# A change to a kernel

A Trainium2 kernel in raw Bass. Each change is traced through the code before it is run; then its result is given, and at the end why.

## The inputs

From the reference program:

~~~python
D_MODEL = 1024
BATCH = 1
SEQ = 1024
DEPTH = 2
DEC_BATCH = 1
DEC_SEQ = 32
PAST_LEN = 256
CHUNK = 64
Q_BLOCK = 128
N_A_LAYERS = DEPTH // 2
N_B_LAYERS = DEPTH - N_A_LAYERS
ALPHA = (2.0 * DEPTH) ** 0.25
BETA = (8.0 * DEPTH) ** -0.25
LN_EPS = 1e-5
RMS_EPS = 1e-6
GDN_HEADS = 8
GDN_DK = 128
GDN_DV = 128
GDN_CONV = 4
GDN_QK = GDN_HEADS * GDN_DK
GDN_V = GDN_HEADS * GDN_DV
GDN_CONV_CH = 2 * GDN_QK + GDN_V
GDN_PROJ = 2 * GDN_QK + 2 * GDN_V + 2 * GDN_HEADS
MLA_HEADS = 8
MLA_NOPE = 128
MLA_ROPE = 64
MLA_V = 128
MLA_KV_LORA = 256
MLA_Q_LORA = 384
ROPE_THETA = 10000.0
MLA_SCALE = (MLA_NOPE + MLA_ROPE) ** -0.5
D_FF = 2816
FFN_CONV = 3
kernel_name = 'hybrid_gdn_mla_streaming_step'
~~~

The reference program's inputs, by name, type and shape:

~~~text
x_prompt: float32 [1, 1024, 1024]
x_sample: float32 [1, 32, 1024]
c_prompt: float32 [1, 1024]
c_sample: float32 [1, 1024]
state_gdn: float32 [1, 1, 8, 128, 128]
state_gdn_conv: float32 [1, 1, 3, 3072]
state_ffn_conv: float32 [1, 2, 2, 5632]
cache_ckv: float32 [1, 256, 256]
cache_kpe: float32 [1, 256, 64]
ada_w: float32 [4, 1024, 3072]
ada_b: float32 [4, 3072]
ln_g: float32 [4, 1024]
ln_b: float32 [4, 1024]
gdn_w_in: float32 [1, 1024, 4112]
gdn_conv_w: float32 [1, 4, 3072]
gdn_a_log: float32 [1, 8]
gdn_dt_bias: float32 [1, 8]
gdn_norm_g: float32 [1, 128]
gdn_w_out: float32 [1, 1024, 1024]
kv_w_down: float32 [1024, 320]
kv_norm_g: float32 [256]
kv_w_up: float32 [256, 2048]
mla_w_dq: float32 [1, 1024, 384]
mla_q_norm_g: float32 [1, 384]
mla_w_uq: float32 [1, 384, 1536]
mla_w_out: float32 [1, 1024, 1024]
ffn_w_in: float32 [2, 1024, 5632]
ffn_b_in: float32 [2, 5632]
ffn_conv_w: float32 [2, 3, 5632]
ffn_conv_b: float32 [2, 5632]
ffn_w_down: float32 [2, 2816, 1024]
~~~

## The kernel

This version passes the check below. Parts that the changes do not touch are left out, as marked.

~~~python
import math
from contextlib import ExitStack
import concourse.bass as bass
from concourse import mybir
D = 1024
KB = D // 128
SEQ, DEC, PAST = 1024, 32, 256
GAP = 4
SAM = SEQ + GAP
T = SAM + DEC
CHS = [(0, 354), (354, 354), (708, 352)]
NCH = len(CHS)
CW = 354
# ... lines 14 to 16 left out
QKVB = 24
ZB = 8
FB = 22
GC, FC = 4, 3
DEPTH = 2
ALPHA = (2.0 * DEPTH) ** 0.25
LN_EPS, RMS_EPS = 1e-5, 1e-6
NSUB = 4
ADAM = 24
SLAB = 1024
# ... lines 27 to 39 left out
P_ADAB = 0
P_LNG = P_ADAB + NSUB * ADAM
# ... lines 42 to 51 left out
NPAR = P_DTB + 8
# ... lines 53 to 62 left out
def constants():
    import numpy as np
    j = np.arange(128)[:, None]
    i = np.arange(128)[None, :]
    same = (j // CHUNK) == (i // CHUNK)
    c = np.zeros((NCST, 128, 128), np.float32)
    c[C_ID] = np.eye(128)
    c[C_ONE] = 1.0
    c[C_CUM] = same & (j <= i)
    c[C_SAME] = same
    c[C_IND0] = (j < CHUNK) & (i >= 0)
    c[C_IND1] = (j >= CHUNK) & (i >= 0)
    c[C_SELC] = (i % 8 == i // 8) & (i < 64) & (j >= 0)
    half = ROPE // 2
    c[C_ROT] = np.where(j == i + half, -1.0, 0.0) * ((i % ROPE) < half) + np.where(j == i - half, 1.0, 0.0) * ((i % ROPE) >= half)
    c[C_NEG] = np.where(same & (j <= i), 0.0, NEG)
    for n, s in enumerate((1,) + LEVELS):
        c[C_MASK + n] = ((i // s) % 2 == 1) & (j // s == i // s - 1)
    return np.ascontiguousarray(c.transpose(1, 0, 2))
def tables():
    import numpy as np
    pos = np.concatenate([np.arange(SEQ), np.zeros(GAP), PAST + np.arange(DEC)]).astype(np.float32)
    inv = (1.0 / (np.float32(THETA) ** (np.arange(0, ROPE, 2, dtype=np.float32) / np.float32(ROPE)))).astype(np.float32)
    ang = (pos[None, :] * np.tile(inv, 4)[:, None]).astype(np.float32)
    cs = np.stack([np.cos(ang), np.sin(ang)], 1).astype(np.float32)
    rows = np.zeros((8, 8, 128), np.float32)
    rows[np.arange(8), np.arange(8)] = 1.0
    m = np.zeros((1, 2, 128), np.float32)
# ... lines 91 to 97 stand in the diff
    ctx = ExitStack()
    with ctx:
        here = [(nc.sbuf_base + 31) // 32 * 32]
        def at(name, shape, dt, offset=None):
            n = 4
            for s in shape[1:]:
                n *= s
            n = (n + 31) // 32 * 32
# ... lines 106 to 108 left out
            return nc.alloc_sbuf_tensor_at(name, shape, dt, offset=o), o + n
        def sb(name, shape, dt=fp32):
            return at(name, shape, dt)[0]
        sems = {}
        def sem(name):
            sems[name] = ctx.enter_context(nc.semaphore(name))
            return sems[name]
        X = sb("X", [128, KB, T])
        RAW = sb("RAW", [128, 2, SLAB])
        WH = [sb(f"WH{n}", [128, SLAB], f32r) for n in range(2)]
        WL = [sb(f"WL{n}", [128, SLAB], f32r) for n in range(2)]
        PAR = sb("PAR", [128, NPAR])
        CST = sb("CST", [128, NCST, 128])
# ... lines 122 to 127 stand in the diff
        HL_AT = here[0]
        HL = sb("HL", [128, KB, T], f32r)
        FREE = here[0]
        ident = CST[:, C_ID, :]
        def r32(n):
            return (n + 31) // 32 * 32
        def phase_memory(start, names):
            out, o = [], start
            for name, shape, dt in names:
                t, o = at(name, shape, dt, o)
                out.append(t)
# ... lines 139 to 149 stand in the diff
        W8 = [128, HEADS, 128]
        OUTT, = phase_memory(HH_AT, [("OUTT", [128, KB, T], fp32)])
        (QKV, QN, KN, KBT, VB, KBE, KD, QE, KNT, QET, GAM, UU, TT, PP, WT, VN, SP0, SD, SS0, AQ, KQ,
         SSQ, RSQ, EXPO, GTT, SMS, AL, EE, EGL, BG, BETAG) = phase_memory(HL_AT, [
            ("QKV", [128, QKVB, 128], fp32)] + [(n, W8, fp32) for n in (
                "QN", "KN", "KBT", "VB", "KBE", "KD", "QE", "KNT", "QET", "GAM", "UU", "TT", "PP", "WT", "VN", "SP0", "SD", "SS0")]
            + [("AQ", [128, HEADS, 2, 128], fp32), ("KQ", [128, HEADS, 2, 128], fp32),
# ... lines 157 to 159 left out
        KQ_AT = HL_AT + 4 * 128 * (QKVB + 18 * HEADS + 2 * HEADS)
        AM = phase_memory(KQ_AT, [("AM0", W8, fp32), ("AM1", W8, fp32)])
        SQ = phase_memory(HL_AT + 4 * 128 * (QKVB + 11 * HEADS), [("SQ0", W8, fp32), ("SQ1", W8, fp32)])
        GX, = phase_memory(HL_AT + 4 * 128 * QKVB, [("GX", [128, 4, GT + 1, HEADS], fp32)])
        ZL, SQC, OG, RS8, ROWS = phase_memory(FREE, [
            ("ZL", [128, 2, T], fp32), ("SQC", [128, 2, T], fp32), ("OG", [128, 2, T], fp32),
            ("RS8", [8, T], fp32), ("ROWS", [8, 8, 128], fp32)])
        LN_AT = FREE + 4 * KB * CW
        SQL, RST = phase_memory((LN_AT + 31) // 32 * 32, [("SQL", [128, KB, CW], fp32), ("RST", [128, CW], fp32)])
        (UF, CF, FT, FH, FL, PSF, TLF) = phase_memory(FREE, [
# ... lines 170 to 173 left out
        CKH, CKL, KPE, QLH, QLL, COSN = phase_memory(LAT_AT, [
            ("CKH", [128, LB, KPAD], f32r), ("CKL", [128, LB, KPAD], f32r), ("KPE", [128, KEYS], fp32),
            ("QLH", [128, QB, T], f32r), ("QLL", [128, QB, T], f32r), ("COSN", [128, 2, T], fp32)])
        CKF, = phase_memory(LAT_AT + 4 * LB * KPAD, [("CKF", [128, LB, KPAD], fp32)])
        QLF, = phase_memory(LAT_AT + 8 * LB * KPAD + r32(4 * KEYS) + r32(4 * QB * T), [("QLF", [128, QB, T], fp32)])
        QPE, QT, KT, VT, PR0, PR1, PT, OH0, OH1, SMX, MSK, QPC = phase_memory(HH_AT, [
# ... lines 180 to 182 left out
        PR, OH = [PR0, PR1], [OH0, OH1]
        OL, = phase_memory(FREE, [("OL", [128, 2, T], fp32)])
        SQM, RSM = phase_memory(FREE, [("SQM", [128, 2, 3, CW], fp32), ("RSM", [128, 2, CW], fp32)])
        PS = ctx.enter_context(nc.psum_tensor("PS", [128, 8, 512], fp32))
        B_ADA = 6
        scr = nc.dram_tensor("scr", (QKVB + ZB, 128, T), fp32, kind="Internal").ap()
        x_ld, par_ld, c_ld = sem("x_ld"), sem("par_ld"), sem("c_ld")
# ... lines 190 to 196 stand in the diff
        x_scaled = sem("x_scaled")
        tmp_rdy, hh_rdy, hl_rdy = sem("tmp_rdy"), sem("hh_rdy"), sem("hl_rdy")
        vec_ch, act_ch, pool_ch = sem("vec_ch"), sem("act_ch"), sem("pool_ch")
        ini = sem("ini")
        out_done = sem("out_done")
        up_done, up_ev = sem("up_done"), sem("up_ev")
        pst_rdy, conv_done, v_done, v_st = sem("pst_rdy"), sem("conv_done"), sem("v_done"), [sem("v_st0"), sem("v_st1")]
        tail_rdy = sem("tail_rdy")
        pool_step, pe_step = sem("pool_step"), sem("pe_step")
        z_ld = [sem("z_ld0"), sem("z_ld1")]
        sqc_rdy, ss_ps, rs_rdy, rb_ps, og_rdy, oh_rdy, ol_rdy, rb_ev = (sem(n) for n in (
            "sqc_rdy", "ss_ps", "rs_rdy", "rb_ps", "og_rdy", "oh_rdy", "ol_rdy", "rb_ev"))
        ln_g, mean_ps, cen_rdy, lsq_rdy, var_ps, std_rdy, nrl_rdy, x_rdy = (sem(n) for n in (
            "ln_g", "mean_ps", "cen_rdy", "lsq_rdy", "var_ps", "std_rdy", "nrl_rdy", "x_rdy"))
        psf_rdy, uf_ev, cf_ch, cf_rdy, sil_rdy, ft_rdy, fh_rdy, fl_rdy, dn_ps, dn_ev, tlf_rdy = (sem(n) for n in (
            "psf_rdy", "uf_ev", "cf_ch", "cf_rdy", "sil_rdy", "ft_rdy", "fh_rdy", "fl_rdy", "dn_ps", "dn_ev", "tlf_rdy"))
        (kv_ld, pad_rdy, msq_rdy, msum_ps, mstd_rdy, mrc_rdy, mnrm_rdy, rot_ps, rot_ev, rot_ch, rope_rdy, lh_rdy, ll_rdy) = (sem(n) for n in (
            "kv_ld", "pad_rdy", "msq_rdy", "msum_ps", "mstd_rdy", "mrc_rdy", "mnrm_rdy", "rot_ps", "rot_ev", "rot_ch", "rope_rdy", "lh_rdy", "ll_rdy"))
        (pj_ps, qv_ev, k_ev, qc_rdy, sc_ps, mx_rdy, ex_rdy, nm_rdy, pt_ps, pt_ev, pu_ps, pu_ev, ov_ps, ov_ev) = (sem(n) for n in (
            "pj_ps", "qv_ev", "k_ev", "qc_rdy", "sc_ps", "mx_rdy", "ex_rdy", "nm_rdy", "pt_ps", "pt_ev", "pu_ps", "pu_ev", "ov_ps", "ov_ev"))
        o_st, o_ld = [sem("o_st0"), sem("o_st1")], [sem("o_ld0"), sem("o_ld1")]
        ab_rdy, ab_ps, gx, bg_rdy = sem("ab_rdy"), sem("ab_ps"), sem("gx"), sem("bg_rdy")
        qkv_ld, gtt_rdy, gbc_rdy, sm_ps, sms_rdy = sem("qkv_ld"), sem("gtt_rdy"), sem("gbc_rdy"), sem("sm_ps"), sem("sms_rdy")
        t1_ps, sq_rdy, ssq_rdy, rsq_rdy, nrm_rdy = sem("t1_ps"), sem("sq_rdy"), sem("ssq_rdy"), sem("rsq_rdy"), sem("nrm_rdy")
        ee_rdy, bgg_rdy, mix_rdy, gb_ps, gam_rdy = sem("ee_rdy"), sem("bgg_rdy"), sem("mix_rdy"), sem("gb_ps"), sem("gam_rdy")
        t2_ps, knt_rdy, kq_rdy, qet_rdy = sem("t2_ps"), sem("knt_rdy"), sem("kq_rdy"), sem("qet_rdy")
        kk_ps, aq_rdy, am_rdy, u_rdy, t_rdy = sem("kk_ps"), sem("aq_rdy"), sem("am_rdy"), sem("u_rdy"), sem("t_rdy")
        tu_ps, pp_ps, pp_rdy, tn_ps, un_ps = sem("tu_ps"), sem("pp_ps"), sem("pp_rdy"), sem("tn_ps"), sem("un_ps")
        wt_ps, wt_rdy, vn_ps, vn_rdy, sn_ps, oo_ps = sem("wt_ps"), sem("wt_rdy"), sem("vn_ps"), sem("vn_rdy"), sem("sn_ps"), sem("oo_ps")
        oo_rdy, sd_rdy, s_rdy, s0_ld, g_ini, rs_ch = sem("oo_rdy"), sem("sd_rdy"), sem("s_rdy"), sem("s0_ld"), sem("g_ini"), sem("rs_ch")
        def need(e, s, count):
# ... lines 228 to 234 stand in the diff
            e.activation(WH[u][:, :], RAW[:, u, :], ACT.Copy).then_inc(hi_done, 1)
        def split_lo(e, n, u):
            need(e, hi_done, n + 1)
            e.tensor_tensor(WL[u][:, :], RAW[:, u, :], WH[u][:, :].bitcast(fp32), ALU.subtract).then_inc(lo_done, 1)
        def three(e, out, w, c, mh, ml, first, last, begins=False):
            mm = e.matmul(out, WH[w][:, c:c + 128], mh, start=first, stop=False)
            if begins:
# ... lines 242 to 244 left out
        def dense(e, n, u, g, gu, ready=None, kb=KB, mh=None, ml=None, c=0, begins=True):
            need(e, hi_done, n + 1)
            need(e, lo_done, n + 1)
            for ch, (c0, cw) in enumerate(CHS):
                if ready:
                    ready(ch)
                need(e, up_ev, 3 * (g - 2) + ch + 1)
# ... lines 252 to 255 left out
        def hin_ready(e, hs):
            def ready(ch):
                need(e, hh_rdy, 3 * hs + ch + 1)
                need(e, hl_rdy, 3 * hs + ch + 1)
# ... lines 260 to 263 left out
                    need(e, s_, n_)
            return ready
        PRO, SAMP = (0, SAM), (SAM, T)
        def pieces(c0, cw):
            out = []
            for st, (a, b) in enumerate((PRO, SAMP)):
                lo, hi = max(a, c0), min(b, c0 + cw)
# ... lines 271 to 296 stand in the diff
                a.wait_ge(tmp_rdy, 3 * hs + ch + 1)
                a.activation(HH[:, :, c0:c0 + cw], TB[:, :, 0:cw], ACT.Copy).then_inc(hh_rdy, 1)
            return hin
        def vec_hin_chunk(v, s, hs):
            def hin(ch):
                c0, cw = CHS[ch]
                if 3 * hs + ch:
                    v.wait_ge(hh_rdy, 3 * hs + ch)
                    v.wait_ge(hl_rdy, 3 * hs + ch)
                if s is None:
                    ins = v.tensor_scalar(TB[:, :, 0:cw], X[:, :, c0:c0 + cw], 1.0 / ALPHA, None, ALU.mult)
                else:
                    for b in range(KB):
                        for a, w, st in pieces(c0, cw):
                            ins = v.tensor_scalar(TB[:, b, a - c0:a - c0 + w], X[:, b, a:a + w], ADA[:, s, KB + b, st:st + 1],
                                                  ADA[:, s, b, st:st + 1], ALU.mult, ALU.add)
                ins.then_inc(tmp_rdy, 1)
                v.wait_ge(hh_rdy, 3 * hs + ch + 1)
                v.wait_ge(tmp_rdy, 3 * hs + ch + 1)
                v.tensor_tensor(HL[:, :, c0:c0 + cw], TB[:, :, 0:cw], HH[:, :, c0:c0 + cw].bitcast(fp32),
                                ALU.subtract).then_inc(hl_rdy, 1)
# ... lines 318 to 340 left out
        def load_qkv(a, i, P):
            need(a, t1_ps, 6 * i)
            for m in range(3):
                a.dma_start(QKV[:, 8 * m:8 * m + 8, 0:P],
                             scr[8 * m:8 * m + 8, :, ds(tile_start(i), P)].rearrange("b p t -> p b t")).then_inc(qkv_ld, 16)
# ... lines 346 to 436 left out
        def act_g(a, i, tile, P_next):
# ... lines 438 to 464 left out
            for g in G2:
                need(a, wt_ps, 2 * i + g + 1)
                a.activation(grp(WT, g)[:, :, 0:P], bank(6 + g, 128, P), ACT.Copy, scale=-1.0).then_inc(wt_rdy, 1)
# ... lines 468 to 475 left out
        def vec_g(v, i, tile, S):
# ... lines 477 to 479 left out
            v.tensor_copy(GTT[:, :], BETAG[:, ds(i, 1), :].rearrange("p a c -> p (a c)")).then_inc(gtt_rdy, 1)
# ... lines 481 to 489 left out
            for m in G2:
                need(v, sq_rdy, 2 * i + m + 1)
                v.tensor_reduce(SSQ[0:P, 8 * m:8 * m + 8], SQ[m][0:P, :, :], AX.X, ALU.add).then_inc(ssq_rdy, 1)
            need(v, rsq_rdy, 2 * i + 2)
            for dst, b, c in ((KN, 2, 8), (QN, 0, 0), (VB, 4, None)):
# ... lines 495 to 497 left out
                v.tensor_tensor(dst[0:P, :, :], two(b, P), sc, ALU.mult).then_inc(nrm_rdy, 1)
# ... lines 499 to 504 left out
            for b in range(4):
                need(v, kk_ps, 4 * i + b + 1)
                v.tensor_tensor(AQ[0:P, 2 * b:2 * b + 2, :, 0:P],
                                PS[0:P, b, :].rearrange("p (h c) -> p h c", h=2)[:, :, 0:2 * P].rearrange("p h (x c) -> p h x c", x=2),
                                GAM[0:P, 2 * b:2 * b + 2, 0:P].unsqueeze(2).to_broadcast([P, 2, 2, P]), ALU.mult).then_inc(aq_rdy, 1)
# ... lines 510 to 522 left out
            for c in range(nch):
                for g in G2:
                    need(v, oo_ps, 4 * i + 2 * c + g + 1)
                    need(v, sd_rdy, 4 * i + 2 * c + g + 1)
                    v.tensor_tensor(grp(S, g), grp(SD, g), PS[:, 4 + g, :].rearrange("p (h c) -> p h c", h=4), ALU.add).then_inc(s_rdy, 1)
        def pool_g(p, i, tile, S):
# ... lines 529 to 531 left out
            p.tensor_copy(KNT[0:P, :, 0:P], GTT[0:P, 0:8].unsqueeze(2).to_broadcast([P, 8, P])).then_inc(gbc_rdy, 1)
            need(p, ssq_rdy, 2 * i + 2)
            p.tensor_scalar(SSQ[0:P, :], SSQ[0:P, :], RMS_EPS, None, ALU.add).then_inc(rs_ch, 1)
# ... lines 535 to 537 left out
            p.tensor_scalar(RSQ[0:P, 0:8], RSQ[0:P, 0:8], 128 ** -0.5, None, ALU.mult).then_inc(rsq_rdy, 1)
            need(p, ee_rdy, i + 1)
            p.tensor_tensor(BG[0:P, :], BETAG[0:P, ds(i, 1), 8:16].rearrange("p a c -> p (a c)"), EE[0:P, 0:8], ALU.mult).then_inc(rsq_rdy, 1)
# ... lines 541 to 543 left out
            for dst, src, sc in ((KBT, KN, beta), (QE, QN, per_head(EE, P, 0)), (KBE, KN, per_head(BG, P, 0)), (KD, KN, per_head(EE, P, 8))):
                p.tensor_tensor(dst[0:P, :, :], src[0:P, :, :], sc, ALU.mult).then_inc(mix_rdy, 1)
            need(p, aq_rdy, 4 * i + 4)
            for n in range(nl + 1):
                if n >= 2:
                    need(p, pp_ps, 10 * i + 2 * (n - 1))
                p.tensor_tensor(AM[n % 2][0:P, :, 0:P], AQ[0:P, :, 0, 0:P],
                                con(C_MASK + n, P, P).unsqueeze(1).to_broadcast([P, 8, P]), ALU.mult).then_inc(am_rdy, 1)
            for c in range(nch):
                for g in G2:
                    need(p, s_rdy, 4 * i + 2 * c)
                    p.tensor_tensor(grp(SD, g), grp(S, g), EGL[:, 8 * c + 4 * g:8 * c + 4 * g + 4].unsqueeze(2).to_broadcast([128, 4, 128]),
                                    ALU.mult).then_inc(sd_rdy, 1)
        G_WO = QKVB + ZB + 1
        OUTS_G = 48
        def act_gate(a):
            a.wait_ge(out_done, OUTS_G)
            a.dma_start(ROWS[:, :, :], rows).then_inc(c_ld, 16)
# ... lines 562 to 568 left out
            for ch, (c0, cw) in enumerate(CHS):
                ins = a.activation(RS8[:, c0:c0 + cw], PS[0:8, ch, 0:cw], ACT.Sqrt, scale=1.0 / 128, bias=EPS[0:8, 1:2])
            ins.then_inc(sqc_rdy, 1)
            for h in range(HEADS):
                if h >= 2:
                    a.wait_ge(og_rdy, h - 1)
                a.dma_start(ZL[:, h % 2, :], scr[QKVB + h, :, :]).then_inc(z_ld[h % 2], 16)
# ... lines 576 to 595 left out
        def vec_gate(v):
            v.wait_ge(sqc_rdy, HEADS + 1)
            v.reciprocal(RS8[:, :], RS8[:, :]).then_inc(rs_rdy, 1)
            for h in range(HEADS):
# ... lines 600 to 602 left out
                for ch, (c0, cw) in enumerate(CHS):
                    v.wait_ge(rb_ps, 3 * h + ch + 1)
                    v.tensor_tensor(OG[:, h % 2, c0:c0 + cw], OUTT[:, h, c0:c0 + cw], PS[:, 3 + (3 * h + ch) % 5, 0:cw], ALU.mult).then_inc(rb_ev, 1)
                v.wait_ge(rb_ev, 3 * h + 3)
                v.wait_ge(z_ld[h % 2], 16 * (h // 2) + 16)
                v.scalar_tensor_tensor(OG[:, h % 2, :], OG[:, h % 2, :], PAR[:, P_GNG:P_GNG + 1], ZL[:, h % 2, :],
                                       ALU.mult, ALU.mult).then_inc(og_rdy, 1)
# ... lines 610 to 622 left out
        def vec_proj(v, s, g0):
            for m in range(KB):
                for ch, (c0, cw) in enumerate(CHS):
                    need(v, up_done, 3 * (g0 + m) + ch + 1)
                    for a, w, st in pieces(c0, cw):
                        ins = v.scalar_tensor_tensor(X[:, m, a:a + w], PS[:, 3 * ((g0 + m) % 2) + ch, a - c0:a - c0 + w],
                                                     ADA[:, s, 2 * KB + m, st:st + 1], X[:, m, a:a + w], ALU.mult, ALU.add)
                    ins.then_inc(up_ev, 1)
# ... lines 631 to 641 left out
        def act_ln(a, q, hin):
# ... lines 643 to 647 left out
            for ch, (c0, cw) in enumerate(CHS):
# ... lines 649 to 651 left out
                a.activation(RST[:, 0:cw], PS[:, 3 + ch, 0:cw], ACT.Sqrt, scale=1.0 / D, bias=EPS[:, 0:1]).then_inc(std_rdy, 1)
                a.wait_ge(nrl_rdy, 3 * q + ch + 1)
                for b in range(KB):
                    ins = a.activation(X[:, b, c0:c0 + cw], TB[:, b, 0:cw], ACT.Identity,
                                       scale=PAR[:, P_LNG + KB * q + b:P_LNG + KB * q + b + 1],
                                       bias=PAR[:, P_LNB + KB * q + b:P_LNB + KB * q + b + 1])
                ins.then_inc(x_rdy, 1)
                hin(ch)
        def vec_ln(v, q, ready, hin):
            ready(v)
            for ch, (c0, cw) in enumerate(CHS):
                v.wait_ge(mean_ps, 3 * q + ch + 1)
                v.scalar_tensor_tensor(X[:, :, c0:c0 + cw], PS[:, ch, 0:cw].unsqueeze(1).to_broadcast([128, KB, cw]), -1.0 / D,
                                       X[:, :, c0:c0 + cw], ALU.mult, ALU.add).then_inc(cen_rdy, 1)
            for ch, (c0, cw) in enumerate(CHS):
# ... lines 667 to 670 left out
                v.tensor_tensor(TB[:, :, 0:cw], X[:, :, c0:c0 + cw], RST[:, 0:cw].unsqueeze(1).to_broadcast([128, KB, cw]),
                                ALU.mult).then_inc(nrl_rdy, 1)
# ... lines 673 to 711 left out
        def act_ffn(a, l, n0, g0):
            x0 = l * FB
            def copy_out(j, f, half):
# ... lines 715 to 721 left out
                for ch, (c0, cw) in enumerate(CHS):
                    need(a, up_done, 3 * g + ch + 1)
                    src = PS[:, 3 * half + ch, :]
                    if c0 + cw <= SEQ:
                        a.activation(UF[:, half, GAP + c0:GAP + c0 + cw], src[:, 0:cw], ACT.Identity, bias=bias).then_inc(up_ev, 1)
                    else:
                        a.activation(UF[:, half, GAP + c0:GAP + SEQ], src[:, 0:SEQ - c0], ACT.Identity, bias=bias)
                        a.activation(UF[:, half, GAP + SAM:GAP + T], src[:, SAM - c0:T - c0], ACT.Identity, bias=bias).then_inc(up_ev, 1)
            def silu(j, f):
                need(a, cf_rdy, x0 + 2 * j + f + 1)
                a.activation(CF[:, 0, :], CF[:, 0, :], ACT.Silu, bias=PSF[:, f, 4:5]).then_inc(sil_rdy, 1)
# ... lines 733 to 773 left out
        def pool_ffn(p, l, n0, g0, hs):
            x0 = l * FB
            def params(j, f):
# ... lines 777 to 780 left out
                ins = p.tensor_copy(UF[:, :, GAP + SAM - (FC - 1):GAP + SAM],
                                    PAR[:, ds(P_FFN + FPW * (l * FB + 2 * j + f), FPW)].rearrange("p (x c) -> p x c", x=2)[:, :, 5:7])
                ins.then_inc(psf_rdy, 1)
            def tails(j, f):
                need(p, up_ev, 3 * (g0 + up_index(j, f, 1)) + 3)
                w = GAP + DEC
                for half in range(2):
                    src = UF[:, half, SEQ + GAP - w:GAP + T].rearrange("p (s c) -> p s c", s=2)[:, :, w - (FC - 1):]
                    ins = p.tensor_copy(TLF[:, ds(2 * j + f, 1), half, :, :].rearrange("p a s c -> p (a s) c"), src)
                ins.then_inc(tlf_rdy, 1)
# ... lines 791 to 816 left out
        def vec_ffn(v, l, s, g0):
            x0, d0 = l * FB, l * 3 * KB * NP
            def conv(j, f):
# ... lines 820 to 823 left out
                for t in range(FC):
                    for half in range(2):
                        src = UF[:, half, GAP - (FC - 1) + t:GAP - (FC - 1) + t + T]
                        w = PSF[:, f, 7 * half + 1 + t:7 * half + 2 + t]
                        if t == 0:
                            ins = v.tensor_scalar(CF[:, half, :], src, w, None, ALU.mult)
                        else:
                            v.wait_ge(cf_ch, 5 * x + 2 * (t - 1) + half + 1)
                            ins = v.scalar_tensor_tensor(CF[:, half, :], src, w, CF[:, half, :], ALU.mult, ALU.add)
                        ins.then_inc(cf_rdy if (t, half) == (2, 1) else cf_ch, 1)
                        yield
            def gate(j, f):
# ... lines 836 to 840 left out
                v.scalar_tensor_tensor(FT[:, :], CF[:, 1, :], PSF[:, f, 11:12], CF[:, 0, :], ALU.add, ALU.mult).then_inc(ft_rdy, 1)
# ... lines 842 to 846 left out
            def mix(j, steps=iter(())):
                for m in range(KB):
                    for ch, (c0, cw) in enumerate(CHS):
                        k = 3 * m + ch
                        need(v, dn_ps, d0 + 3 * KB * j + k + 1)
                        for a, w, st in pieces(c0, cw):
                            ins = v.scalar_tensor_tensor(X[:, m, a:a + w], PS[:, 6 + k % 2, a - c0:a - c0 + w],
                                                         ADA[:, s, 2 * KB + m, st:st + 1], X[:, m, a:a + w], ALU.mult, ALU.add)
                        ins.then_inc(dn_ev, 1)
# ... lines 856 to 888 left out
        def act_rms(a, r, buf, nb, g):
# ... lines 890 to 895 left out
            def root(ch):
# ... lines 897 to 900 left out
                a.activation(RSM[:, ch % 2, 0:cw], PS[:, 6 + ch % 2, 0:cw], ACT.Sqrt, scale=1.0 / (128 * nb), bias=EPS[:, 1:2]).then_inc(mstd_rdy, 1)
# ... lines 902 to 916 left out
        def vec_rms(v, r, buf, nb, gain):
            for ch, (c0, cw) in enumerate(CHS):
# ... lines 919 to 921 left out
                for b in range(nb):
                    ins = v.scalar_tensor_tensor(buf[:, b, c0:c0 + cw], buf[:, b, c0:c0 + cw], PAR[:, gain + b:gain + b + 1],
                                                 RSM[:, ch % 2, 0:cw], ALU.mult, ALU.mult)
                ins.then_inc(mnrm_rdy, 1)
# ... lines 926 to 932 left out
        def vec_rope(v, z, buf, tmp):
            for ch, (c0, cw) in enumerate(CHS):
# ... lines 935 to 938 left out
                v.tensor_tensor(tmp[:, c0:c0 + cw], PS[:, 6 + (3 * z + ch) % 2, 0:cw], COSN[:, 1, c0:c0 + cw], ALU.mult).then_inc(rot_ev, 1)
                v.tensor_tensor(buf[:, c0:c0 + cw], buf[:, c0:c0 + cw], COSN[:, 0, c0:c0 + cw], ALU.mult).then_inc(rot_ch, 1)
                v.wait_ge(rot_ev, n)
                v.wait_ge(rot_ch, n)
                v.tensor_tensor(buf[:, c0:c0 + cw], buf[:, c0:c0 + cw], tmp[:, c0:c0 + cw], ALU.add).then_inc(rope_rdy, 1)
        def act_evac(a, g, out):
            for ch, (c0, cw) in enumerate(CHS):
                need(a, up_done, 3 * g + ch + 1)
                a.activation(out[:, c0:c0 + cw], PS[:, 3 * (g % 2) + ch, 0:cw], ACT.Copy).then_inc(up_ev, 1)
# ... lines 948 to 961 left out
        def pe_head(e, i, u):
# ... lines 963 to 1005 left out
            for t in range(NQ):
# ... lines 1007 to 1009 left out
                if P < 128:
                    e.sem_inc(pe_step, 1)
# ... lines 1012 to 1025 left out
        def act_head(a, i, u):
# ... lines 1027 to 1035 left out
            def weights(t):
# ... lines 1037 to 1040 left out
                a.activation(PR[t % 2][0:P, 0:nk], scores(t), ACT.Exp, scale=SCALE, bias=SMX[0:P, 1, t:t + 1],
                             accum_out=SMX[0:P, 2, t:t + 1]).then_inc(ex_rdy, 1)
            weights(0)
            weights(1)
            for t in range(NQ):
# ... lines 1046 to 1051 left out
                ins = a.activation(PT[:, 0:len(full), 0:P], bank(4, 128, P)[:, 0:len(full), :], ACT.Copy)
                for m, kw in rest:
                    ins = a.activation(PT[0:kw, m, 0:P], PS[0:kw, 4, m * 128:m * 128 + P], ACT.Copy)
                ins.then_inc(pt_ev, 1)
# ... lines 1056 to 1062 left out
            a.dma_start(scr[ds(h, 1), :, :].rearrange("a p n -> p (a n)"), OH[u][:, :]).then_inc(o_st[u], 16)
        def vec_head(v, i, u):
# ... lines 1065 to 1068 left out
            def top(t):
# ... lines 1070 to 1074 left out
                v.tensor_scalar(SMX[0:P, 1, t:t + 1], SMX[0:P, 0, t:t + 1], -SCALE, None, ALU.mult).then_inc(mx_rdy, 1)
            top(0)
            top(1)
            for t in range(NQ):
# ... lines 1079 to 1083 left out
                v.tensor_scalar(PR[t % 2][0:P, 0:nk], PR[t % 2][0:P, 0:nk], SMX[0:P, 3, t:t + 1], None, ALU.mult).then_inc(nm_rdy, 1)
# ... lines 1085 to 1090 left out
        def pool_head(p, i, u):
            h = 2 * i + u
            if u == 0:
                all_here(p, (sc_ps, NQ * h))
                p.tensor_copy(QPC[:, :], QPE[:, ds(i, 1), :].rearrange("p a c -> p (a c)")).then_inc(qc_rdy, 1)
# ... lines 1096 to 1124 left out
        def act_rest(a):
# ... lines 1126 to 1131 left out
            a.dma_start(o_fcv[0], TLF[:, :, :, :, :]).then_inc(out_done, 16)
            a.wait_ge(out_done, 64)
            act_ln(a, 1, act_hin_chunk(a, 2))
            a.dma_start(CKF[:, :, T:KEYS], pckv).then_inc(kv_ld, 16)
            a.dma_start(KPE[:, T:KEYS], pkpe).then_inc(kv_ld, 16)
            a.dma_start(COSN[:, :, :], cs).then_inc(kv_ld, 16)
# ... lines 1138 to 1142 left out
            a.dma_start(o_ckv, CKF[:, :, 0:T]).then_inc(out_done, 16)
# ... lines 1144 to 1147 left out
            a.dma_start(o_kpe, KPE[0:ROPE, 0:T]).then_inc(out_done, 16)
# ... lines 1149 to 1158 left out
            a.dma_start(MSK[:, :, :], msk).then_inc(c_ld, 16)
# ... lines 1160 to 1177 left out
            a.dma_start(o_fcv[1], TLF[:, :, :, :, :]).then_inc(out_done, 16)
            a.wait_ge(out_done, 112)
            act_ln(a, 3, no_hin)
        def pool_rest(p):
# ... lines 1182 to 1188 left out
            all_here(p, (up_ev, 3 * G_MO), (rope_rdy, 15))
            for u in range(2):
                ins = p.memset(OH[u][:, SEQ:SAM], 0.0)
            with p.Fori(0, HEADS // 2) as i:
# ... lines 1193 to 1199 left out
        def vec_rest(v):
# ... lines 1201 to 1215 left out
            with v.Fori(0, HEADS // 2) as i:
# ... lines 1217 to 1220 left out
            vec_ffn(v, 1, 3, G_F1)
            vec_ln(v, 3, mixed_down(1), no_hin)
        def final_outputs(sp):
            sp.wait_ge(x_rdy, 12)
            sp.dma_start(y, X[:, :, :]).then_inc(out_done, 16)
            sp.wait_ge(out_done, 128)
        block = ctx.enter_context(nc.Block())
# ... lines 1228 to 1233 stand in the diff
            def load(n, u, wait=True):
                if wait:
                    need(sp, hi_done, n - 1)
                    need(sp, lo_done, n - 1)
                sp.dma_start(RAW[:, u, :], ws[ds(n, 1), :, :].rearrange("a p n -> p (a n)")).then_inc(raw_ld[u], 16)
            load(0, 0, False)
            load(1, 1, False)
            with sp.Fori(1, NSLAB // 2) as i:
                for u in range(2):
                    load(2 * i + u, u)
            if NSLAB % 2:
                load(NSLAB - 1, 0)
            final_outputs(sp)
# ... lines 1247 to 1263 stand in the diff
                        if z:
                            if ch == 0:
                                need(act, v_st[u], 16 * i)
                            act.activation(VV[u][:, c0:c0 + cw], PS[:, 3 * u + ch, 0:cw], ACT.Silu).then_inc(up_ev, 1)
                            continue
                        if ch == 0:
                            need(act, conv_done, n - 1)
                            need(act, tail_rdy, n - 1)
                        if c0 + cw <= SEQ:
                            act.activation(UB[u][:, GAP + c0:GAP + c0 + cw], PS[:, 3 * u + ch, 0:cw], ACT.Copy).then_inc(up_ev, 1)
                        else:
                            act.activation(UB[u][:, GAP + c0:GAP + SEQ], PS[:, 3 * u + ch, 0:SEQ - c0], ACT.Copy)
                            act.activation(UB[u][:, GAP + SAM:GAP + T], PS[:, 3 * u + ch, SAM - c0:T - c0], ACT.Copy).then_inc(up_ev, 1)
                    if z:
                        need(act, up_ev, 3 * n + 3)
                    else:
                        need(act, conv_done, n + 1)
                        need(act, v_st[u], 16 * i)
# ... lines 1282 to 1289 stand in the diff
                body(i, True)
            n = QKVB + ZB
            split_hi(act, n + 1, 1)
            for ch, (c0, cw) in enumerate(CHS):
                need(act, up_done, 3 * n + ch + 1)
                act.activation(AB[:, c0:c0 + cw], PS[:, ch, 0:cw], ACT.Copy).then_inc(up_ev, 1)
            need(act, ab_ps, 1)
# ... lines 1297 to 1301 left out
            act.activation(AL[:, :], PAR[:, P_ALOG:P_ALOG + 8], ACT.Exp).then_inc(gx, 1)
            for u in range(2):
                need(act, v_st[u], 16 * (QKVB + ZB) // 2)
            need(act, tail_rdy, QKVB)
            act.dma_start(o_gcv, TAIL[:, :, :, :]).then_inc(out_done, 16)
            act.wait_ge(out_done, 16)
            act.dma_start(SS0[:, :, :], s0).then_inc(s0_ld, 16)
            load_qkv(act, 0, 128)
            with act.Fori(0, GT - 1) as i:
# ... lines 1311 to 1314 left out
            act.dma_start(o_gdn, SP0[:, :, :]).then_inc(out_done, 16)
            act.dma_start(s_gdn, SS0[:, :, :]).then_inc(out_done, 16)
            act_rest(act)
        @block.gpsimd
        def _(pool):
# ... lines 1320 to 1325 left out
            pool.sem_inc(tail_rdy, 2)
            pool.sem_inc(v_st[0], 16)
            pool.sem_inc(v_st[1], 16)
            split_lo(pool, 0, 0)
            pool.wait_ge(par_ld, 32)
            with pool.Fori(0, QKVB // 2) as i:
                for u in range(2):
                    n = 2 * i + u
                    need(pool, conv_done, n - 1)
                    c = PAR[:, ds(P_GCV + GPW * n, GPW)]
                    pool.tensor_copy(PST[:, u, :], c)
                    pool.tensor_copy(UB[u][:, GAP + SAM - (GC - 1):GAP + SAM], PAR[:, ds(P_GCV + GPW * n + GC, GC - 1)]).then_inc(pst_rdy, 1)
                    split_lo(pool, n + 1, 1 - u)
                    need(pool, up_ev, 3 * n + 3)
                    pool.tensor_copy(TAIL[:, ds(n, 1), :, :].rearrange("p a s c -> p (a s) c"), hist_cols(u)).then_inc(tail_rdy, 1)
            with pool.Fori(QKVB // 2, (QKVB + ZB) // 2) as i:
                for u in range(2):
                    split_lo(pool, 2 * i + u + 1, 1 - u)
            split_lo(pool, QKVB + ZB + 1, 1)
            for u in range(2):
                need(pool, v_st[u], 16 * (QKVB + ZB) // 2)
# ... lines 1347 to 1351 left out
            with pool.Fori(0, GT) as i:
# ... lines 1353 to 1356 left out
        @block.vector
        def _(v):
            v.sem_inc(conv_done, 2)
            v.wait_ge(par_ld, 32)
            v.wait_ge(x_ld, 16)
            for b in range(0, KB, 4):
                v.tensor_scalar(X[:, b:b + 4, :], X[:, b:b + 4, :], ALPHA, None, ALU.mult).then_inc(x_scaled, 1)
# ... lines 1364 to 1370 stand in the diff
                for u in range(2):
                    n = 2 * i + u
                    need(v, pst_rdy, n + 1)
                    need(v, up_ev, 3 * n + 3)
                    need(v, v_done, n - 1)
                    src = lambda j: UB[u][:, GAP - (GC - 1) + j:GAP - (GC - 1) + j + T]
                    v.tensor_scalar(CV[u][:, :], src(0), PST[:, u, 0:1], None, ALU.mult).then_inc(vec_ch, 1)
                    for j in range(1, GC):
# ... lines 1379 to 1386 stand in the diff
            v.tensor_tensor(GX[:, 0], PS[:, 0, 0:(GT + 1) * 16].rearrange("p (t c) -> p t c", c=16)[:, :, 8:16],
                            PAR[:, P_DTB:P_DTB + 8].unsqueeze(1).to_broadcast(shp), ALU.add).then_inc(bg_rdy, 1)
            need(v, bg_rdy, 1)
            v.tensor_scalar(GX[:, 1], GX[:, 0], 0.0, None, ALU.min).then_inc(bg_rdy, 1)
            v.tensor_scalar(GX[:, 3], GX[:, 0], 0.0, None, ALU.max).then_inc(bg_rdy, 1)
            need(v, bg_rdy, 3)
            v.tensor_tensor(GX[:, 1], GX[:, 1], GX[:, 3], ALU.subtract).then_inc(bg_rdy, 1)
            need(v, gx, 4)
            v.tensor_tensor(GX[:, 0], GX[:, 3], GX[:, 2], ALU.add).then_inc(bg_rdy, 1)
            need(v, bg_rdy, 5)
            v.scalar_tensor_tensor(BETAG[:, :, 0:8], GX[:, 0], -1.0, AL[:, :].unsqueeze(1).to_broadcast(shp), ALU.mult, ALU.mult).then_inc(bg_rdy, 1)
            need(v, bg_rdy, 6)
            with v.Fori(0, GT) as i:
                vec_g(v, i, PROMPT_TILE, SP0)
            vec_g(v, GT, SAMPLE_TILE, SS0)
# ... lines 1402 to 1418 stand in the diff
            with pe.Fori(QKVB // 2, (QKVB + ZB) // 2) as i:
                body(i, True)
            dense(pe, QKVB + ZB, 0, QKVB + ZB, 0)
            need(pe, up_ev, 3 * (QKVB + ZB + 1))
            for t in range(GT + 1):
                mm = pe.transpose(PS[:, 0, t * 16:t * 16 + 16], AB[0:16, tile_start(t):tile_start(t) + 128], CST[0:16, C_ID, 0:16])
            mm.then_inc(ab_ps, 1)
            with pe.Fori(0, GT) as i:
                pe_g(pe, i, PROMPT_TILE, SP0)
# ... lines 1428 to 1434 stand in the diff
    import numpy as np
    f = lambda a: np.asarray(a, np.float32) if a.dtype != np.float32 else a
    A = {k: np.asarray(v) for k, v in i.items()}
    xT = np.zeros((T, D), np.float32)
# ... lines 1439 to 1445 stand in the diff
        return w.reshape(k // 128, 128, m // 128, 128).transpose(2, 1, 0, 3).reshape(m // 128, 128, k)
    def put(n, s):
        ws[n:n + s.shape[0], :, :s.shape[2]] = s
    win = np.zeros((D, (QKVB + ZB + 1) * 128), np.float32)
    win[:, :A["gdn_w_in"].shape[2]] = A["gdn_w_in"][0]
    put(S_A, cols(win))
    put(S_WO, cols(A["gdn_w_out"][0]))
    for l, s in ((0, S_F0), (1, S_F1)):
        up = cols(A["ffn_w_in"][l])
        down = A["ffn_w_down"][l].reshape(FB // 2, 2, 128, 2, 512).transpose(0, 3, 2, 1, 4).reshape(FB, 128, SLAB)
# ... lines 1456 to 1461 left out
    kvd = A["kv_w_down"]
    put(S_KV, cols(np.concatenate([kvd, kvd[:, 256:]], 1)))
    put(S_DQ, cols(A["mla_w_dq"][0]))
    uq = A["mla_w_uq"][0].reshape(384, HEADS, 192)
    qp = cols(np.ascontiguousarray(uq[:, :, 128:]).reshape(384, HEADS * 64))
    put(S_QP, np.concatenate([qp[0::2], qp[1::2]], 2))
    up = A["kv_w_up"].reshape(256, HEADS, 256)
    qn = cols(np.ascontiguousarray(uq[:, :, :128]).reshape(384, HEADS * 128))
    kn = cols(np.ascontiguousarray(up[:, :, :128]).reshape(256, HEADS * 128))
# ... lines 1471 to 1477 stand in the diff
    par[:, P_LNG:P_LNB] = blk(A["ln_g"])
    par[:, P_LNB:P_GCV] = blk(A["ln_b"])
    g = np.concatenate([A["gdn_conv_w"][0], A["state_gdn_conv"][0, 0]])
    par[:, P_GCV:P_FFN] = g.reshape(GPW, QKVB, 128).transpose(2, 1, 0).reshape(128, -1)
    for l in range(DEPTH):
        g = np.concatenate([A["ffn_b_in"][l:l + 1], A["ffn_conv_w"][l], A["ffn_conv_b"][l:l + 1], A["state_ffn_conv"][0, l]])
        g = g.reshape(7, 2, FB, 128).transpose(3, 2, 1, 0).reshape(128, -1)
        par[:, P_FFN + l * FB * FPW:P_FFN + (l + 1) * FB * FPW] = g
    par[:, P_GNG] = A["gdn_norm_g"][0]
    par[:, P_KVG:P_QG] = blk(A["kv_norm_g"])
    par[:, P_QG:P_ALOG] = blk(A["mla_q_norm_g"][0])
    par[:, P_ALOG:P_DTB] = A["gdn_a_log"][0][None, :]
    par[:, P_DTB:] = A["gdn_dt_bias"][0][None, :]
# ... lines 1491 to 1497 stand in the diff
    tok = lambda a: a.transpose(2, 1, 0).reshape(a.shape[2], -1)
    y = tok(r["y"])
    g = r["o_gcv"].transpose(2, 3, 1, 0).reshape(2, 1, 1, GC - 1, -1)
    f = r["o_fcv"].transpose(4, 0, 5, 3, 2, 1).reshape(2, 1, DEPTH, FC - 1, -1)
    ckv, kpe = tok(r["o_ckv"]), r["o_kpe"].T
    return (y[None, :SEQ], y[None, SAM:], r["o_gdn"].transpose(1, 0, 2)[None, None], g[0], f[0], ckv[None, :SEQ], kpe[None, :SEQ],
            r["s_gdn"].transpose(1, 0, 2)[None, None], g[1], f[1], ckv[None, SAM:], kpe[None, SAM:])
def kernel(**inputs):
# ... lines 1506 to 1510 left out
    args = [nc.dram_tensor(n, arrays[n].shape, mybir.dt.float32, kind="ExternalInput").ap() for n in _INS]
    args += [nc.dram_tensor(n, s, mybir.dt.float32, kind="ExternalOutput").ap() for n, s in _OUTS]
    build(nc, *args)
    r = run_bass_kernel_spmd(nc, [arrays], core_ids=[0]).results[0]
    return unpack(r)
~~~

## The check

Each version is built for the chip and then run in the instruction-level simulator with its race detector on. The run must end, and the outputs must be finite and agree with the reference within bounds. A version can fail by a data race, a semaphore race, a deadlock, NaN or inf, wrong values, a read of memory that it has not written, or a refusal by the build. The simulator fills memory that was never written with NaN and refuses most reads of bytes that still belong to an earlier tile. The race detector takes semaphore waits and drains, with what follows from them, as order. Queue order serves between TensorE's matmuls and transposes, except in the row-tile case below; on another engine it does not order a compute instruction's write after an earlier compute instruction's read, whatever the distance. It also counts as data races, when nothing orders them, two engines on one PSUM bank and 32-partition quadrant, reads included; two matmuls from different row tiles of one tiling mode into one bank and quadrant; and two Pool instructions in which different Q7 cores both read or both write the same 16 partitions, the cores being counted from each operand's start partition. A wait on an engine's compute instruction covers its earlier compute instructions. Most reads of SBUF or PSUM bytes last written under another tensor's name are refused, padding included.

## Change 1, to the kernel above

~~~diff
--- before.py
+++ after.py
@@ -91,7 +91,7 @@
     m[0, 0, :CHUNK] = 1.0
     m[0, 1, CHUNK:] = NEG
     return np.ascontiguousarray(cs), rows, m
-def build(nc, xT, cT, ws, wada, par, cst, s0, cs, rows, msk, pckv, pkpe, y, o_gdn, o_gcv, s_gdn, o_fcv, o_ckv, o_kpe):
+def build(nc, xT, cT, cB, ws, wada0, wada, par, cst, s0, cs, rows, msk, pckv, pkpe, y, o_gdn, o_gcv, s_gdn, o_fcv, o_ckv, o_kpe):
     fp32, f32r = mybir.dt.float32, mybir.dt.float32r
     ALU, ACT, AX = mybir.AluOpType, mybir.ActivationFunctionType, mybir.AxisListType
     ds = bass.ds
@@ -122,6 +122,7 @@
         ADA = sb("ADA", [128, NSUB, ADAM, 2])
         CT = sb("CT", [128, KB, 2])
         SC = sb("SC", [128, KB, 2])
+        ACC = sb("ACC", [128, 2, 3, 2])
         EPS = sb("EPS", [128, 2])
         HH_AT = here[0]
         HH = sb("HH", [128, KB, T], f32r)
@@ -139,11 +140,13 @@
             assert o <= nc.SBUF_PARTITION_SIZE_BYTES - 64, (names[0][0], o)
             return out
         TB, ADR, U0, U1, CV0, CV1, V0, V1, TAIL, PST = phase_memory(FREE, [
-            ("TB", [128, KB, CW], fp32), ("ADR", [128, 3, SLAB], fp32),
+            ("TB", [128, KB, CW], fp32), ("ADR", [128, 6, SLAB], fp32),
             ("U0", [128, GAP + T], fp32), ("U1", [128, GAP + T], fp32),
             ("CV0", [128, T], fp32), ("CV1", [128, T], fp32),
             ("V0", [128, T], fp32), ("V1", [128, T], fp32),
             ("TAIL", [128, QKVB, 2, 3], fp32), ("PST", [128, 2, GPW], fp32)])
+        CB, = phase_memory(FREE, [("CB", [128, 2, D], fp32)])
+        AD0 = [phase_memory(o, [(f"AD0{n}", [128, KB, D], fp32)])[0] for n, o in enumerate((HH_AT, HL_AT, FREE))]
         UB, CV, VV = [U0, U1], [CV0, CV1], [V0, V1]
         AB_AT = (nc.SBUF_PARTITION_SIZE_BYTES - 64 - 4 * (T + 128 - DEC)) // 32 * 32
         AB, = phase_memory(AB_AT, [("AB", [128, T + 128 - DEC], fp32)])
@@ -190,7 +193,9 @@
         raw_ld = [sem(f"raw_ld{n}") for n in range(2)]
         hi_done, lo_done = sem("hi_done"), sem("lo_done")
         ws_begun = sem("ws_begun")
-        ada_ld = [sem(f"ada_ld{n}") for n in range(3)]
+        ada0_ld = [sem(f"ada0_ld{n}") for n in range(3)]
+        ada_ld = [sem(f"ada_ld{n}") for n in range(6)]
+        ada0_ps, cb_ld, cb_rdy, ada_ch, ada_sum = sem("ada0_ps"), sem("cb_ld"), sem("cb_rdy"), sem("ada_ch"), sem("ada_sum")
         ada_used = sem("ada_used")
         sc_done = sem("sc_done")
         ada_done = sem("ada_done")
@@ -228,7 +233,7 @@
             e.wait_ge(s, count + CREDIT.get(s, 0))
             if not isinstance(count, int) and e.engine == mybir.EngineType.Pool:
                 e.sem_inc(pool_step, 1)
-        CREDIT = {ada_used: 3, up_ev: 6, conv_done: 2, tail_rdy: 2, v_st[0]: 16, v_st[1]: 16, v_done: 2, dn_ev: 2}
+        CREDIT = {ada_used: 6, up_ev: 6, conv_done: 2, tail_rdy: 2, v_st[0]: 16, v_st[1]: 16, v_done: 2, dn_ev: 2}
         def split_hi(e, n, u):
             need(e, raw_ld[u], (n - u) * 8 + 16)
             need(e, ws_begun, n)
@@ -271,26 +276,44 @@
                 if lo < hi:
                     out.append((lo, hi - lo, st))
             return out
-        def pe_ada_turn(e, t):
-            for u in range(3):
-                need(e, ada_ld[u], 16 * t + 16)
-                for k in range(KB):
-                    mm = e.matmul(PS[:, B_ADA, ds(6 * t + 2 * u, 2)], ADR[:, u, k * 128:(k + 1) * 128], SC[:, k, :],
-                                  start=(k == 0), stop=(k == KB - 1))
-                mm.then_inc(ada_used, 1)
-        def load_ada_turn(e, t):
-            for u in range(3):
-                need(e, ada_used, 3 * t + u - 2)
-                e.dma_start(ADR[:, u, :], wada[ds(3 * t + u, 1), :, :].rearrange("a p n -> p (a n)")).then_inc(ada_ld[u], 16)
-        def vec_ada(v, s, upto):
-            need(v, ada_used, ADAM * (upto + 1))
-            b = PAR[:, P_ADAB + s * ADAM:P_ADAB + (s + 1) * ADAM].unsqueeze(2).to_broadcast([128, ADAM, 2])
-            src = PS[:, B_ADA, s * 2 * ADAM:(s + 1) * 2 * ADAM].rearrange("p (m c) -> p m c", c=2)
-            v.tensor_tensor(ADA[:, s, :, :], src, b, ALU.add).then_inc(ada_done, 1)
-            v.wait_ge(ada_done, 3 * s + 1)
-            v.tensor_scalar(ADA[:, s, KB:2 * KB, :], ADA[:, s, KB:2 * KB, :], 1.0, 1.0 / ALPHA, ALU.add, ALU.mult).then_inc(ada_done, 1)
-            v.tensor_scalar(ADA[:, s, 2 * KB:, :], ADA[:, s, 2 * KB:, :], 1.0, None, ALU.add).then_inc(ada_done, 1)
-            v.wait_ge(ada_done, 3 * s + 3)
+        def pe_ada(e):
+            for t in range(3):
+                e.wait_ge(ada0_ld[t], 16)
+                for m in range(KB):
+                    for k in range(KB):
+                        mm = e.matmul(PS[:, B_ADA, 2 * (KB * t + m):2 * (KB * t + m) + 2], AD0[t][:, m, k * 128:(k + 1) * 128], SC[:, k, :],
+                                      start=(k == 0), stop=(k == KB - 1))
+            mm.then_inc(ada0_ps, 1)
+        def vec_ada(v):
+            v.wait_ge(ada0_ps, 1)
+            b = PAR[:, P_ADAB:P_ADAB + ADAM].unsqueeze(2).to_broadcast([128, ADAM, 2])
+            v.tensor_tensor(ADA[:, 0, :, :], PS[:, B_ADA, 0:2 * ADAM].rearrange("p (m c) -> p m c", c=2), b, ALU.add).then_inc(ada_done, 1)
+            v.wait_ge(ada_done, 1)
+            vec_ada_constants(v, 0, 1)
+            v.wait_ge(ada_done, 3)
+        def vec_ada_constants(v, s, e):
+            v.tensor_scalar(ADA[:, s:e, KB:2 * KB, :], ADA[:, s:e, KB:2 * KB, :], 1.0, 1.0 / ALPHA, ALU.add, ALU.mult).then_inc(ada_done, 1)
+            v.tensor_scalar(ADA[:, s:e, 2 * KB:, :], ADA[:, s:e, 2 * KB:, :], 1.0, None, ALU.add).then_inc(ada_done, 1)
+        def load_ada(e, n, u):
+            for q in range(3):
+                need(e, ada_used, 3 * (n - 2) + q + 1)
+                e.dma_start(ADR[:, 3 * u + q, :], wada[ds(3 * n + q, 1), :, :].rearrange("a p n -> p (a n)")).then_inc(ada_ld[3 * u + q], 16)
+        def vec_ada_sums(v, n, u, i):
+            for q in range(3):
+                need(v, ada_ld[3 * u + q], 16 * i + 16)
+                need(v, cb_rdy, 1)
+                for st in range(2):
+                    if st:
+                        need(v, ada_ch, 3 * n + q + 1)
+                    else:
+                        need(v, ada_used, 3 * n + q)
+                    ins = v.tensor_tensor_reduce(out=PS[:, B_ADA:B_ADA + 2, :].rearrange("p b c -> p (b c)"), in0=ADR[:, 3 * u + q, :], in1=CB[:, st, :],
+                                                 scale=1.0, scalar=0.0, op0=ALU.mult, op1=ALU.add, accum_out=ACC[:, u, q, st:st + 1])
+                    ins.then_inc(ada_used if st else ada_ch, 1)
+            need(v, ada_used, 3 * n + 3)
+            need(v, ada_ch, 3 * n + 3)
+            v.tensor_tensor(ADA[:, :, :, :].rearrange("p s m c -> p (s m) c")[:, ds(3 * n + ADAM, 3), :], ACC[:, u, :, :],
+                            PAR[:, ds(3 * n + P_ADAB + ADAM, 3)].unsqueeze(2).to_broadcast([128, 3, 2]), ALU.add).then_inc(ada_sum, 1)
         def act_hin_chunk(a, hs):
             def hin(ch):
                 c0, cw = CHS[ch]
@@ -1228,6 +1251,8 @@
         @block.sync
         def _(sp):
             sp.dma_start(CT[:, :, :], cT).then_inc(c_ld, 16)
+            for t in range(3):
+                sp.dma_start(AD0[t][:, :, :], wada0[:, KB * t:KB * t + KB, :]).then_inc(ada0_ld[t], 16)
             sp.dma_start(PAR[:, :], par).then_inc(par_ld, 16)
             sp.dma_start(X[:, :, :], xT).then_inc(x_ld, 16)
             sp.dma_start(CST[:, :, :], cst).then_inc(par_ld, 16)
@@ -1247,17 +1272,20 @@
         @block.scalar
         def _(act):
             act.sem_inc(v_done, 2)
+            act.sem_inc(ada_used, 6)
             act.wait_ge(c_ld, 16)
             act.activation(SC[:, :, :], CT[:, :, :], ACT.Silu).then_inc(sc_done, 1)
-            with act.Fori(0, ADAM // 3) as i:
-                load_ada_turn(act, i)
             split_hi(act, 0, 0)
             every(act_hin_chunk(act, 0))
+            need(act, hl_rdy, 3)
+            act.dma_start(CB[:, :, :], cB).then_inc(cb_ld, 16)
+            act.wait_ge(cb_ld, 16)
+            act.activation(CB[:, :, :], CB[:, :, :], ACT.Silu).then_inc(cb_rdy, 1)
             def body(i, z):
-                if not z:
-                    load_ada_turn(act, 2 * i + ADAM // 3)
                 for u in range(2):
                     n = 2 * i + u
+                    if not z:
+                        load_ada(act, n, u)
                     split_hi(act, n + 1, 1 - u)
                     for ch, (c0, cw) in enumerate(CHS):
                         need(act, up_done, 3 * n + ch + 1)
@@ -1282,8 +1310,6 @@
                         act.activation(VV[u][:, :], CV[u][:, :], ACT.Silu).then_inc(v_done, 1)
                         need(act, v_done, n + 1)
                     act.dma_start(scr[ds(n, 1), :, :].rearrange("a p n -> p (a n)"), VV[u][:, :]).then_inc(v_st[u], 16)
-                    if u == 0 and not z:
-                        load_ada_turn(act, 2 * i + 1 + ADAM // 3)
             with act.Fori(0, QKVB // 2) as i:
                 body(i, False)
             with act.Fori(QKVB // 2, (QKVB + ZB) // 2) as i:
@@ -1364,7 +1390,7 @@
             n_ln = KB * (NSUB - 1)
             for c in (P_LNG, P_LNB):
                 v.tensor_scalar(PAR[:, c:c + n_ln], PAR[:, c:c + n_ln], ALPHA, None, ALU.mult).then_inc(x_scaled, 1)
-            vec_ada(v, 0, 0)
+            vec_ada(v)
             v.wait_ge(x_scaled, 4)
             every(vec_hin_chunk(v, 0, 0))
             with v.Fori(0, QKVB // 2) as i:
@@ -1379,8 +1405,10 @@
                         v.wait_ge(vec_ch, n * (GC - 1) + j)
                         v.scalar_tensor_tensor(CV[u][:, :], src(j), PST[:, u, j:j + 1], CV[u][:, :], ALU.mult, ALU.add)\
                             .then_inc(vec_ch if j < GC - 1 else conv_done, 1)
-            for q in range(1, NSUB):
-                vec_ada(v, q, NSUB - 1)
+                    vec_ada_sums(v, n, u, i)
+            need(v, ada_sum, QKVB)
+            vec_ada_constants(v, 1, NSUB)
+            v.wait_ge(ada_done, 5)
             need(v, ab_ps, 1)
             need(v, gx, 1)
             shp = [128, GT + 1, 8]
@@ -1402,17 +1430,13 @@
             vec_rest(v)
         @block.tensor
         def _(pe):
-            pe.sem_inc(ada_used, 3)
             pe.sem_inc(up_ev, 6)
             pe.sem_inc(dn_ev, 2)
             pe.wait_ge(sc_done, 1)
-            with pe.Fori(0, ADAM // 3) as i:
-                pe_ada_turn(pe, i)
+            pe_ada(pe)
             def body(i, z, ready=None):
                 for u in range(2):
                     dense(pe, 2 * i + u, u, 2 * i + u, u, ready if u == 0 else None)
-                    if not z:
-                        pe_ada_turn(pe, 2 * i + u + ADAM // 3)
             body(0, False, hin_ready(pe, 0))
             with pe.Fori(1, QKVB // 2) as i:
                 body(i, False)
@@ -1428,7 +1452,7 @@
             need(pe, s0_ld, 16)
             pe_g(pe, GT, SAMPLE_TILE, SS0)
             pe_rest(pe)
-_INS = ["xT", "cT", "ws", "wada", "par", "cst", "s0", "cs", "rows", "msk", "pckv", "pkpe"]
+_INS = ["xT", "cT", "cB", "ws", "wada0", "wada", "par", "cst", "s0", "cs", "rows", "msk", "pckv", "pkpe"]
 _OUTS = [("y", (128, KB, T)), ("o_gdn", (128, HEADS, 128)), ("o_gcv", (128, QKVB, 2, GC - 1)), ("s_gdn", (128, HEADS, 128)),
          ("o_fcv", (DEPTH, 128, FB, 2, 2, 2)), ("o_ckv", (128, LB, T)), ("o_kpe", (ROPE, T))]
 def pack(i):
@@ -1439,7 +1463,9 @@
     xT[:SEQ] = A["x_prompt"][0]
     xT[SAM:] = A["x_sample"][0]
     fm = lambda a: np.ascontiguousarray(a.reshape(a.shape[0], -1, 128).transpose(2, 1, 0))
-    cT = fm(np.concatenate([A["c_prompt"], A["c_sample"]]))
+    c = np.concatenate([A["c_prompt"], A["c_sample"]])
+    cT = fm(c)
+    cB = np.ascontiguousarray(np.broadcast_to(c[None], (128,) + c.shape))
     ws = np.zeros((NSLAB, 128, SLAB), np.float32)
     def cols(w):
         k, m = w.shape
@@ -1471,7 +1497,8 @@
     vn = cols(np.ascontiguousarray(up[:, :, 128:]).reshape(256, HEADS * 128))
     put(S_HD, np.concatenate([qn, kn, vn], 2))
     put(S_MO, cols(A["mla_w_out"][0]))
-    wada = np.concatenate([cols(A["ada_w"][s]) for s in range(NSUB)])
+    wada0 = np.ascontiguousarray(cols(A["ada_w"][0]).transpose(1, 0, 2))
+    wada = np.ascontiguousarray(A["ada_w"][1:].transpose(0, 2, 1)).reshape((NSUB - 1) * ADAM, 128, D)
     par = np.zeros((128, NPAR), np.float32)
     blk = lambda a: a.reshape(-1, 128).T
     par[:, P_ADAB:P_LNG] = blk(A["ada_b"])
@@ -1491,7 +1518,7 @@
     cs, rows, msk = tables()
     ck = A["cache_ckv"][0]
     kp = A["cache_kpe"][0].T
-    return {"cs": cs, "rows": rows, "msk": msk, "pckv": fm(ck), "pkpe": np.concatenate([kp, kp]), "xT": fm(xT), "cT": cT, "ws": ws, "wada": wada, "par": par, "cst": constants(),
+    return {"cs": cs, "rows": rows, "msk": msk, "pckv": fm(ck), "pkpe": np.concatenate([kp, kp]), "xT": fm(xT), "cT": cT, "cB": cB, "ws": ws, "wada0": wada0, "wada": wada, "par": par, "cst": constants(),
             "s0": np.ascontiguousarray(A["state_gdn"][0, 0].transpose(1, 0, 2))}
 def unpack(r):
     import numpy as np
~~~

### Trace

1. The diff, in order.
   - `build` gains `cB` and `wada0`. `ACC` [128,2,3,2] is added before `HH_AT`.
   - `ADR` grows from 3 to 6 slabs. `CB` overlays FREE. `AD0[0..2]` overlay HH, HL and FREE.
   - New semaphores are `ada0_ld`, three more `ada_ld` (now six), `ada0_ps`, `cb_ld`, `cb_rdy`, `ada_ch` and `ada_sum`. The `ada_used` credit becomes 6.
   - PE computes only sublayer 0. Vector computes sublayers 1 to 3 with `tensor_tensor_reduce` into PSUM banks 6 and 7 and into `ACC`.
   - The sync, scalar, vector and tensor bodies are rewired. `pack` makes `cB`, `wada0` and a transposed `wada`.

2. Does the first projection have the right weights? `cols` gives (24,128,1024) and the transpose gives [128,24,1024]. PE reads `AD0[t][:, m, k*128:(k+1)*128]`, with m block 8t+m, into columns 2(8t+m). The last pair is t=2, m=7, columns 46 and 47. Each group runs its eight k matmuls before the next `start`, so clearing bits over the bank loses no open sum. `vec_ada` reads columns 0 to 47 after `ada0_ps` reaches 1, which covers every earlier matmul.

3. Are the AD0 overlays safe? Each is 8*1024*4 = 32768 bytes. HH and HL hold 33920 each. At FREE, TB takes 8*354*4 = 11328 and ADR takes 24576, so U0 starts at +35904, beyond AD0[2]. TB's first writer is `vec_hin_chunk`, after `vec_ada`, hence after PE finished. HH follows `tmp_rdy`, and HL is written by vector after that. Each is rewritten in full over T before it is read, so no old name survives in a read.

4. CB takes 8192 bytes over TB. Could it overwrite TB while TB is still read? `need(act, hl_rdy, 3)` waits for vector's third subtraction, which itself waited for `hh_rdy` 3. Both readers are finished. The scalar queue then waits for `cb_ld` 16 before the in-place Silu, and vector waits for `cb_rdy` 1. ADR loads are issued after this, so AD0[2] is dead by then.

5. Credits for ADR. `load_ada` waits for `ada_used` at 3(n-2)+q+1+6 = 3n+q+1.
   - n=0 waits for 1, 2, 3 and n=1 for 4, 5, 6, met by `act.sem_inc(ada_used, 6)`.
   - n=2, q=0 waits for 7, which is the first finished st=1 reduction of slab n=0, the former user of slot 0.
   - n=23, q=2 waits for 72 = 6+66, meaning sums through n=21, q=2.
   
   Vector's first wait is for 6, so its own increments cannot mix with the scalar queue's credit. Each `ada_ld` slot has one load in flight, and vector waits for 16i+16, up to 192.

6. Do the Vector reductions race with each other in PSUM? st=0 waits for `ada_used` 3n+q+6, the previous st=1 instruction. st=1 waits for `ada_ch` 3n+q+1, its own st=0 instruction. Both overwrites of banks 6 and 7 are ordered. The final add waits for both counts at 3n+3, so all six ACC values are complete.

7. ACC slot u is rewritten at n+2, and `ada_sum` is not waited inside the loop. Is the write after the read of slab n unordered? Slab n+1's convolution follows that read, and its `v.wait_ge(vec_ch, ...)` waits on later Vector instructions, which covers the read. The suspicion closes without `ada_sum`.

8. Who else touches banks 6 and 7? `dense` uses 3u+ch, banks 0 to 5, as do the scalar reads. The transposes of AB use bank 0. PE's next phase could reach banks 6 and 7 after `up_ev`, yet conv_done 24 precedes sums(23), so that chain alone does not cover them. Vector raises `bg_rdy` only after the sums, and its `need(v, gx, 4)` needs scalar results in GX built from `bg_rdy` values. PE's first matmuls of that phase into bank 6 wait for `gtt_rdy`, which a later vector instruction raises, after the sums. The scalar lines 1297 to 1301 are left out, but GX[2], used by vector, has to be made from GX[1].

9. The Vector operands: in0 and in1 are fp32 in SBUF from partition 0, and the output is fp32 in PSUM. The Trainium skill's PSUM page allows Vector fp32 writes there and limits only tensor inputs from PSUM to one. The one-bank limit concerns matmul output; this output is 1024 elements over two adjacent banks. Both SBUF inputs start in one quadrant.

10. Values. `wada` row block (s-1)*24+m holds output columns on partitions and inputs along the free axis, and `cB` is the same c on every partition. The sum over 1024 products is the projection. Block 3n+24 runs from 24 to 95 in both `ADA` and the bias. `vec_ada_constants(v, 1, NSUB)` follows `ada_sum` 24, and `ada_done` ends at 1+2+2 = 5.

11. Could the loop deadlock? At slab n the scalar queue needs sums(n-2). It has already waited for conv(n-1), which lies behind sums(n-2) on vector. Sums(n) need loads issued at the head of slab n. No cycle appears.

12. Shifted overlays. With 966 parameter columns and about 15 constants (inferred), FREE lies near 138880 and phase A ends near 200960 above the base. The recurrence phase from HL_AT already reaches about 207360 plus small tensors in passing code and moves by just 64 bytes; its exact end cannot be formed.
    SP0, near 178688, now meets U0 and U1 instead of CV1 and V0. Pool's last tail read of U1 precedes its `split_lo` of slab 33. PE, scalar and `v_st` then lead back to Pool's wait, so a clear there is ordered. SS0 meets CV0 and CV1, read before `v_done`. TAIL meets KQ, and its store is waited with `out_done` 16.

13. Removed waits: PE no longer uses ADR, and its `up_ev` waits still guard banks 0 to 5. `ada_used` has no PE user left. Semaphores grow by 11.

14. The forecast is a pass. The riskiest new access is Vector's scratch write to banks 6 and 7, closed by the alternating `ada_ch` and `ada_used` waits and, towards the next phase, by `gtt_rdy`, which vector raises after the sums. Residual doubt sits in the left-out phase lines and the 64 added bytes.

Verdict before the run: it passes the check (chance of passing: 80 in 100).

### Result

The version passed the check.

## Why change 1 passed

A near version failed with a data race:

~~~text
RaceCondition: Single-core race (core 0)
WRITE(PS) without proper synchronization with prior op WRITE(PS) which is DVE instruction #47, but this WRITE is only synchronized with DVE instructions through #45.
Prior Instruction I-2928 : DVE TENSOR_TENSOR_REDUCE wait:S[cb_rdy]>=1 out=[dt.float32@PS_set+3072:[[4096, 128], [1, 1024]], dt.float32@ACC_60_set:[[12, 128], [1, 1]]] in=[dt.float32@ADR_65_set:[[6144, 128], [1, 1024]], dt.float32@CB_74_set:[[2048, 128], [1, 1024]], 0, 1] isa_opcode=174 verify=True op_name=TENSOR_TENSOR_REDUCE rd1_en=True subdim=0 shape=CustomDveShape.TTSS imm2=0.0 row=1 perf_max=0 stateful=False 
[cut]
~~~

From that version to this one:

~~~diff
--- before.py
+++ after.py
@@ -304,4 +304,8 @@
                 need(v, cb_rdy, 1)
                 for st in range(2):
+                    if st:
+                        need(v, ada_ch, 3 * n + q + 1)
+                    else:
+                        need(v, ada_used, 3 * n + q)
                     ins = v.tensor_tensor_reduce(out=PS[:, B_ADA:B_ADA + 2, :].rearrange("p b c -> p (b c)"), in0=ADR[:, 3 * u + q, :], in1=CB[:, st, :],
                                                  scale=1.0, scalar=0.0, op0=ALU.mult, op1=ALU.add, accum_out=ACC[:, u, q, st:st + 1])
~~~

Every `tensor_tensor_reduce` in `vec_ada_sums` writes its elementwise product to the same 1024 elements of PSUM, `PS[:, B_ADA:B_ADA + 2, :]`, banks 6 and 7. Of its two outputs only `accum_out` moves, from one `ACC` column to the next. The two reductions of a pair, and the pairs of successive q, therefore overwrite the same bytes.

Two lines order them. The st=1 instruction has `need(v, ada_ch, 3 * n + q + 1)`, reached only when its own st=0 instruction has completed. The st=0 instruction has `need(v, ada_used, 3 * n + q)`, which with the credit of 6 is reached when the previous st=1 instruction has completed.

The near version lacks exactly these waits. Its message names WRITE(PS) against a prior WRITE(PS) by `TENSOR_TENSOR_REDUCE` I-2928, with output at `PS_set+3072`, which is bank 6, and 1024 elements. The later write was synchronized with DVE instructions only through #45, while the prior one is #47. The second instruction is cut off; it is likely the next reduction.

The deciding rule comes from the check and the message: Vector queue order does not order two writes, and a semaphore wait does. The Trainium skill's VectorE page likewise says that the DRAIN does not make a same-engine read-after-write safe; it does not measure this write pair.

On a chip. No chip run of this version is shown, and a pass in the simulator leaves that open.

The trace in hindsight. Step 6 decided it: it found both waits and the values 3n+q+6 and 3n+q+1, and these are the lines the near version lacks. 

Step 8 rested on left-out scalar lines for the link through `gx`, and step 12 on inferred sizes and unprinted phase lines. The pass settles in the simulator the doubts of both: the handover of banks 6 and 7 to the next phase, the shifted overlays and the space.

To carry over. When reductions on Vector are added for their accumulator output, check the discarded elementwise output too: if successive instructions share that scratch, each needs a wait that covers the one before or an explicit drain between them.
